# A change to a kernel

A Trainium2 kernel in Tile. Each change is traced through the code before it is run; then its result is given, and at the end why.

## The inputs

From the reference program:

~~~python
D_MODEL = 1024
BATCH = 1
SEQ = 256
DEPTH = 2
DEC_BATCH = 8
DEC_SEQ = 8
PAST_LEN = 2048
PAGE_SIZE = 128
N_MIXERS = 2
N_LRU = (DEPTH + 1) // 2
N_RWKV = DEPTH // 2
D_RNN = D_MODEL
LRU_BLOCKS = 4
LRU_BLOCK_W = D_RNN // LRU_BLOCKS
CONV_W = 4
RG_C = 8.0
HEAD_SIZE = 64
RWKV_HEADS = D_MODEL // HEAD_SIZE
D_DECAY_LORA = 64
D_AAA_LORA = 64
D_MV_LORA = 32
D_GATE_LORA = 160
D_FF = 2816
FFN_RES = 0.5
N_MOD = 9
NORM_EPS = 1e-6
GN_EPS = HEAD_SIZE * 1e-5
kernel_name = 'hybrid_rglru_rwkv7_adaln_macaron_step'
~~~

The reference program's inputs, by name, type and shape:

~~~text
x_prompt: float32 [1, 256, 1024]
x_sample: float32 [8, 8, 1024]
state_lru_h: float32 [1, 8, 1024]
state_lru_conv: float32 [1, 8, 3, 1024]
state_rwkv_shift: float32 [1, 8, 1024]
state_rwkv_wkv: float32 [1, 8, 16, 64, 64]
c_prompt: float32 [1, 1024]
c_sample: float32 [8, 1024]
ada_w: float32 [2, 1024, 9216]
ada_b: float32 [2, 9216]
ffn_w_in: float32 [2, 2, 1024, 5632]
ffn_w_out: float32 [2, 2, 2816, 1024]
lru_w_in: float32 [1, 1024, 2048]
lru_conv_w: float32 [1, 4, 1024]
lru_conv_b: float32 [1, 1024]
lru_gate_w: float32 [1, 4, 256, 512]
lru_gate_b: float32 [1, 4, 512]
lru_lambda: float32 [1, 1024]
lru_w_out: float32 [1, 1024, 1024]
rwkv_mu: float32 [1, 6, 1024]
rwkv_w_rkv: float32 [1, 3, 1024, 1024]
rwkv_w_o: float32 [1, 1024, 1024]
rwkv_w0: float32 [1, 1024]
rwkv_w1: float32 [1, 1024, 64]
rwkv_w2: float32 [1, 64, 1024]
rwkv_a0: float32 [1, 1024]
rwkv_a1: float32 [1, 1024, 64]
rwkv_a2: float32 [1, 64, 1024]
rwkv_v0: float32 [0, 1024]
rwkv_v1: float32 [0, 1024, 32]
rwkv_v2: float32 [0, 32, 1024]
rwkv_g1: float32 [1, 1024, 160]
rwkv_g2: float32 [1, 160, 1024]
rwkv_k_k: float32 [1, 1024]
rwkv_k_a: float32 [1, 1024]
rwkv_r_k: float32 [1, 16, 64]
rwkv_ln_w: float32 [1, 1024]
rwkv_ln_b: float32 [1, 1024]
final_gain: float32 [1024]
~~~

## The kernel

This version passes the check below. Parts that the changes do not touch are left out, as marked.

~~~python
from contextlib import ExitStack
import numpy as np
import concourse.bass as bass
import concourse.tile as tile
from concourse import mybir
from concourse._compat import with_exitstack
F32 = mybir.dt.float32
F32R = mybir.dt.float32r
AF = mybir.ActivationFunctionType
ALU = mybir.AluOpType
PSUM = bass.MemoryType.PSUM
DRAM = bass.MemoryType.DRAM
D = 1024
NT = D // 128
TP, NB, TS = 256, 8, 8
T = TP + NB * TS
NC = T + 10
# ... lines 18 to 24 left out
VECS = ["conv_b", "cw0", "cw1", "cw2", "cw3", "gb_r", "gb_i", "lam",
        "mu0", "mu1", "mu2", "mu3", "mu4", "mu5", "w0", "a0", "k_k", "k_a", "r_k", "ln_w", "ln_b", "gain"]
V = {n: i for i, n in enumerate(VECS)}
class Weights:
# ... lines 29 to 32 left out
    def _load(self):
        i = self.loaded
        ap, _, n = self.blocks[i]
# ... lines 36 to 39 left out
    def _make(self):
        i = self.made
        _, split, n = self.blocks[i]
        if split:
            raw = self.raw.pop(i)
            hi = self.split_p.tile([128, 1024], F32R, tag="hi", name="hi")
            lo = self.split_p.tile([128, 1024], F32R, tag="lo", name="lo")
            self.nc.scalar.copy(out=hi[:, :n], in_=raw[:, :n])
            self.nc.vector.tensor_tensor(out=lo[:, :n], in0=raw[:, :n], in1=hi.bitcast(F32)[:, :n], op=ALU.subtract)
            self.ready[i] = (hi, lo)
# ... lines 50 to 64 left out
    def take(self, n):
        self._run(self.pos + n)
        out = [self.ready.pop(self.pos + j) for j in range(n)]
        return out
    def drop(self, n):
        for j in range(n):
            self.raw.pop(self.pos + j, None)
        self.pos += n
@with_exitstack
def trunk_kernel(ctx: ExitStack, tc: tile.TileContext, I: dict, O: dict, upto=99):
    nc = tc.nc
    const = ctx.enter_context(tc.tile_pool(name="const", bufs=1))
    big = ctx.enter_context(tc.tile_pool(name="big", bufs=1))
    rawp = ctx.enter_context(tc.tile_pool(name="rawp", bufs=N_RAW))
    splp = ctx.enter_context(tc.tile_pool(name="splp", bufs=N_SPLIT))
    stat = ctx.enter_context(tc.tile_pool(name="stat", bufs=1))
    X = [big.tile([128, NT, T], F32, tag="x", name="x")]
    mod = const.tile([128, 18, NT, 10], F32, name="mod")
    adab = const.tile([128, 18, NT], F32, name="adab")
    vec = const.tile([128, len(VECS), NT], F32, name="vec")
    cls = const.tile([128, NT], F32, name="cls")
    ncls = const.tile([128, NT], F32, name="ncls")
    eye = const.tile([128, 128], F32, name="eye")
    ones = const.tile([128, 128], F32, name="ones")
    sct = const.tile([128, NT, 32], F32, name="sct")
# ... lines 90 to 95 stand in the diff
        return ap.rearrange("p (b t) -> p b t", t=TS)
    def bc(ap):
        return ap.rearrange("p (b u) -> p b u", u=1).to_broadcast([128, NB, TS])
    def mm3(ps, n, w, rhs, k0, nk, first, last):
        wh, wl = w
        xh, xl = rhs
        for k in range(nk):
            a, b = wh[:, k * 128:k * 128 + 128], wl[:, k * 128:k * 128 + 128]
            st, sp = first and k == 0, last and k == nk - 1
            nc.tensor.matmul(ps[:, :n], a, xh[:, k0 + k, :n], start=st, stop=False)
            nc.tensor.matmul(ps[:, :n], a, xl[:, k0 + k, :n], start=False, stop=False)
            nc.tensor.matmul(ps[:, :n], b, xh[:, k0 + k, :n], start=False, stop=sp)
    class Ada:
# ... lines 109 to 120 left out
        def finish(self):
# ... lines 122 to 129 left out
            bias = adab[:, m:m + 2].rearrange("p m (h c u) -> p (m h) c u", h=2, u=1)
            for c in range(4):
                nc.vector.tensor_tensor(
                    out=dst[:, q0:q1, c, 0:9], in0=tr[:, c, q0:q1, 0:9],
                    in1=bias[:, q0:q1, c, :].to_broadcast([128, q1 - q0, 9]), op=ALU.add)
            for h in self.halves:
                kind = (m + h) % 9
                if kind in (1, 4, 7, 5):
                    nc.vector.tensor_scalar(mod[:, m + h], mod[:, m + h], 1.0, None, op0=ALU.add)
                elif kind in (2, 8):
                    nc.vector.tensor_scalar(mod[:, m + h], mod[:, m + h], 0.5, 0.5, op0=ALU.mult, op1=ALU.add)
    class Norm:
        def __init__(self, sc=None, sh=None):
            self.sc, self.sh = sc, sh
            if sc is not None:
                self.xh = big.tile([128, NT, NC], F32R, tag="xh", name="xh")
                self.xl = big.tile([128, NT, NC], F32R, tag="xl", name="xl")
        def shift_cols(self):
            src = mod[:, self.sh]
            nc.scalar.copy(out=self.xh[:, :, T:NC], in_=src)
            nc.vector.tensor_tensor(out=self.xl[:, :, T:NC], in0=src, in1=self.xh.bitcast(F32)[:, :, T:NC], op=ALU.subtract)
        def scale(self, i):
            sc = mod[:, self.sc, i]
            xh, xl = self.xh, self.xl
            xhf = xh.bitcast(F32)
            nc.scalar.activation(out=xh[:, i, 0:TP], in_=X[0][:, i, 0:TP], func=AF.Copy, scale=sc[:, 0:1])
            nc.vector.scalar_tensor_tensor(out=xl[:, i, 0:TP], in0=X[0][:, i, 0:TP], scalar=sc[:, 0:1],
                                           in1=xhf[:, i, 0:TP], op0=ALU.mult, op1=ALU.subtract)
# ... lines 158 to 168 left out
        def tile(self, i):
            if self.sc is not None:
                if i == 0:
                    self.shift_cols()
                self.scale(i)
            self.stats(i)
        def finish(self, psum, tag="ada"):
# ... lines 176 to 186 left out
    items = []
    st = {}
    def item(blocks, fn):
        items.append((blocks, fn))
    def ada_items(p, halves=(0, 1)):
        out = []
        for k in range(NT):
            for h in halves:
                def fn(w, k=k, h=h):
                    if (k, h) == (0, halves[0]):
                        st["ada", p] = Ada(p, halves, stat, st["psum"])
                    st["ada", p].step(w[0], k, h)
                out.append(([(I["ada_w"][p, k, h], False, 1024)], fn))
        out.append(([], None))
        out.append(([], lambda w: st["ada", p].finish()))
        return out
    def ffn_items(l, s, gm, nxt):
# ... lines 204 to 206 left out
        def start(w):
            es = st[key, "es"] = ExitStack()
            hid = es.enter_context(tc.tile_pool(name=f"hid{l}{s}", bufs=1))
            st[key, "tmp"] = es.enter_context(tc.tile_pool(name=f"fft{l}{s}", bufs=2))
            ps = st["psum"] = es.enter_context(tc.tile_pool(name=f"ffps{l}{s}", bufs=1, space=PSUM))
# ... lines 212 to 215 left out
        def gate(w, j):
            psum, tmp, n = st["psum"], st[key, "tmp"], st["norm"]
            pg = psum.tile([128, 512], F32, tag="mm", bufs=5, name="pg")
            mm3(pg, NC, w[0], (n.xh, n.xl), 0, NT, True, True)
            sg = tmp.tile([128, 10], F32, tag="sg", name="sg")
# ... lines 221 to 226 left out
        def up(w, j):
            psum, tmp, n = st["psum"], st[key, "tmp"], st["norm"]
            g = st[key, "g"]
            pu = psum.tile([128, 512], F32, tag="mm", bufs=5, name="pu")
# ... lines 231 to 264 left out
    def lru_items(nxt):
        out = []
        L = {}
        def seg(t):
            return t[:, 0:TP + 3], t[:, TP + 3:CW].rearrange("p (b t) -> p b t", t=TS + 3)
        def start(w):
            es = L["es"] = ExitStack()
            P = L["p"] = es.enter_context(tc.tile_pool(name="lru", bufs=1))
            L["t"] = es.enter_context(tc.tile_pool(name="lrut", bufs=2))
            st["psum"] = es.enter_context(tc.tile_pool(name="lrups", bufs=1, space=PSUM))
# ... lines 275 to 281 left out
                L[n] = P.tile([128, NT, T], dt, name="L" + n)
            st["norm"].finish(st["psum"])
        out.append(([], start))
        def rec(w, i):
            psum, tmp, n = st["psum"], L["t"], st["norm"]
# ... lines 287 to 312 left out
        def gates(w, n):
            psum, tmp = st["psum"], L["t"]
            wh, wl = w[0]
            for s in range(2):
                i = 2 * n + s
                for g, dst, b in ((0, "r", "gb_r"), (1, "a", "gb_i")):
                    ps = psum.tile([128, 512], F32, tag="mm", bufs=5, name="pgt")
                    for k in range(2):
                        c = k * 512 + g * 256 + s * 128
                        hi, lo = wh[:, c:c + 128], wl[:, c:c + 128]
                        xh, xl = L["xch"][:, 2 * n + k], L["xcl"][:, 2 * n + k]
# ... lines 324 to 328 left out
        def recur(w, n):
            tmp = L["t"]
# ... lines 331 to 342 left out
            for i in ii:
                a, u = L["a"][:, i], L["xc"][:, i]
                nc.vector.tensor_tensor(out=u, in0=u, in1=th[i], op=ALU.mult)
                a0, u0 = s3(a[:, TP:T])[:, :, 0], s3(u[:, TP:T])[:, :, 0]
# ... lines 347 to 356 left out
        def gate(w, i):
            psum, tmp, n = st["psum"], L["t"], st["norm"]
# ... lines 359 to 366 left out
        def mix(i0, i1):
            tmp = L["t"]
# ... lines 369 to 384 left out
            ps = st["psum"].tile([128, 512], F32, tag="mm", bufs=5, name="po")
# ... lines 386 to 390 left out
        for m in range(NT):
            out.append(([(I["lru_out"][m], True, 1024)], lambda w, m=m: outm(w, m)))
        return out
    def final(w):
        es = ExitStack()
        ps = es.enter_context(tc.tile_pool(name="fps", bufs=1, space=PSUM))
        fp = es.enter_context(tc.tile_pool(name="fin", bufs=1))
# ... lines 398 to 403 left out
        es.close()
    def rwkv_items(nxt):
        out = []
        R = {}
        C5 = 5
        def it(fn, blocks=()):
            out.append((list(blocks), fn))
        def c5(ap):
            return ap.rearrange("p (c t) -> p c t", t=64)
        def start(w):
            st["adatag"] = "p7"
            es = R["es"] = ExitStack()
            P = R["p"] = es.enter_context(tc.tile_pool(name="rw", bufs=1))
            R["dram"] = es.enter_context(tc.tile_pool(name="rwd", bufs=1, space=DRAM))
            st["psum"] = es.enter_context(tc.tile_pool(name="rwps", bufs=1, space=PSUM))
            for n, sh in (("mask", [128, 2, 128]), ("bones", [128, 128]), ("sel", [128, 64]), ("reset", [128, T]),
                          ("shift", [128, NT, NB])):
                R[n] = P.tile(sh, F32, name="c_" + n)
                nc.scalar.dma_start(out=R[n], in_=I[n])
            R["h"] = P.tile([128, NT, T], F32, tag="h", name="h")
            R["d"] = P.tile([128, NT, T], F32, tag="d", name="d")
            R["AR"] = P.tile([128, NT, C5, 2, 64], F32, name="AR")
            R["MP"] = P.tile([128, 64, 2, 64], F32, name="MP")
            R["MS"] = P.tile([128, 16, 2, 64], F32, name="MS")
            R["bv"] = P.tile([128, NT, T], F32, name="bv")
            R["zwa"] = P.tile([128, 2, T], F32, name="zwa")
            R["sg"] = P.tile([128, 2, T], F32, name="sg")
            R["PC"] = P.tile([128, NT, 12], F32, name="PC")
            R["nd2"] = P.tile([64, NT, C5, 2], F32, name="nd2")
            R["nsh"] = P.tile([128, NT, 9], F32, name="nsh")
            R["gneps"] = P.tile([128, 1], F32, name="gneps")
            nc.gpsimd.memset(R["gneps"], GN_EPS)
            nc.gpsimd.memset(R["zwa"], 0.0)
            nc.gpsimd.memset(R["sg"], 0.0)
            st["norm"].finish(st["psum"], "p0")
        it(start)
        def hd(w, i):
# ... lines 441 to 443 left out
            nc.scalar.activation(out=h[:, 0:TP], in_=h[:, 0:TP], func=AF.Identity, scale=sc[:, 0:1], bias=sh[:, 0:1])
            hs, ds = s3(h[:, TP:T]), s3(d[:, TP:T])
            nc.vector.tensor_tensor(out=hs, in0=hs, in1=bc(sc[:, 1:9]), op=ALU.mult)
            nc.vector.tensor_tensor(out=hs, in0=hs, in1=bc(sh[:, 1:9]), op=ALU.add)
            nc.vector.tensor_tensor(out=d[:, 1:TP], in0=h[:, 0:TP - 1], in1=h[:, 1:TP], op=ALU.subtract)
            nc.gpsimd.tensor_scalar(d[:, 0:1], h[:, 0:1], -1.0, None, op0=ALU.mult)
            nc.gpsimd.tensor_tensor(out=ds[:, :, 1:], in0=hs[:, :, 0:TS - 1], in1=hs[:, :, 1:], op=ALU.subtract)
            nc.gpsimd.tensor_tensor(out=ds[:, :, 0], in0=R["shift"][:, i], in1=hs[:, :, 0], op=ALU.subtract)
            nc.gpsimd.tensor_copy(out=R["nsh"][:, i, 0:1], in_=h[:, TP - 1:TP])
            nc.gpsimd.tensor_copy(out=R["nsh"][:, i, 1:9], in_=hs[:, :, TS - 1])
            if i == NT - 1:
# ... lines 455 to 506 stand in the diff
            return ps
# ... lines 508 to 525 stand in the diff
            for t in R["Dp"]:
                nc.gpsimd.memset(t[64:128, :, 0], 0.0)
                nc.gpsimd.memset(t[0:64, :, 1], 0.0)
            R["Dt"] = [P.tile([128, 4, C5, 128], F32, tag=n, name="Dt") for n in ("h", "d")]
            R["Mp"] = R["dram"].tile([64, 64, 64], F32, name="Mp")
            R["Ms"] = R["dram"].tile([16, 64, 64], F32, name="Ms")
        it(prep_start)
        def prep(w, i):
            tp, psum = R["tp"], st["psum"]
            AR = R["AR"][:, i]
            MP, MS = R["MP"][:, 8 * i:8 * i + 8], R["MS"][:, 2 * i:2 * i + 2]
            k, r = AR[:, :, 0, :], AR[:, :, 1, :]
            Dp = R["Dp"][i % 2]
            w2a2 = w[0]
            zw = psum.tile([128, 512], F32, tag="p2", name="zw")
            nc.tensor.matmul(zw[:, :T], w2a2[:, :128], R["zwa"][:, 0], start=True, stop=True)
            za = psum.tile([128, 512], F32, tag="p3", name="za")
# ... lines 543 to 550 stand in the diff
            sq = tp.tile([128, T], F32, tag="sq", bufs=1, name="sqk")
            nc.scalar.activation(out=c5(kk[:, 0]), in_=k, func=AF.Copy, scale=v("k_k", i))
            nc.scalar.activation(out=c5(sq), in_=k, func=AF.Square, scale=v("k_k", i))
            Pd = tp.tile([128, 4 * 65 + NB * 9], F32, tag="Pd", bufs=1, name="Pd")
            Pp = Pd[:, 0:260].rearrange("p (c t) -> p c t", t=65)
            Ps = Pd[:, 260:].rearrange("p (b t) -> p b t", t=9)
            nc.gpsimd.memset(Pp[:, :, 0], 1.0)
            nc.gpsimd.memset(Ps[:, :, 0], 1.0)
            nc.scalar.activation(out=Pp[:, :, 1:], in_=c5(L[:, 0:TP]), func=AF.Exp, scale=-DECAY)
            nc.scalar.activation(out=Ps[:, :, 1:], in_=s3(L[:, TP:T]), func=AF.Exp, scale=-DECAY)
            nc.scalar.activation(out=ap[:, 1], in_=L, func=AF.Exp, scale=DECAY)
# ... lines 562 to 570 stand in the diff
                s = slice(64 * h, 64 * h + 64)
                nc.vector.tensor_tensor(out=Dp[s, :, h].rearrange("p c e t -> p e c t"),
                                        in0=kk[s].rearrange("p e (c t) -> p e c t", t=64),
                                        in1=ap[s].rearrange("p e (c t) -> p e c t", t=64), op=ALU.mult)
            nc.vector.tensor_tensor(out=k[:, 0:4], in0=c5(kk[:, 0, 0:TP]), in1=Pp[:, :, 0:64], op=ALU.mult)
            nc.vector.tensor_tensor(out=s3(k[:, 4]), in0=s3(kk[:, 0, TP:T]), in1=Ps[:, :, 0:TS], op=ALU.mult)
            nc.vector.tensor_tensor(out=r[:, 0:4], in0=r[:, 0:4], in1=Pp[:, :, 1:], op=ALU.mult)
            nc.vector.tensor_tensor(out=s3(r[:, 4]), in0=s3(r[:, 4]), in1=Ps[:, :, 1:], op=ALU.mult)
            pn = psum.tile([128, 512], F32, tag="p2", name="pn")
            for c in range(C5):
                nc.tensor.matmul(pn[0:64, c * 64:c * 64 + 64], sq[:, c * 64:c * 64 + 64], R["sel"], start=True, stop=True)
            pb = psum.tile([128, 512], F32, tag="p3", name="pb")
# ... lines 583 to 589 stand in the diff
                for c in range(c0, c1):
                    for h in range(2):
                        nc.tensor.matmul(g[:, c - c0, h], Dp[:, c, h].rearrange("p e t -> p (e t)"),
                                         AR[:, c].rearrange("p e t -> p (e t)"), start=True, stop=True)
                m = R["mask"][:, 0 if n < 2 else 1]
                nn = 2 * (c1 - c0)
                o = MP[:, 4 * n:4 * n + 4] if n < 2 else MS
                nc.vector.tensor_tensor(out=o.rearrange("p m e t -> p m (e t)"),
                                        in0=g[:, 0:c1 - c0].rearrange("p c h t -> p (c h) t"),
                                        in1=m.rearrange("p (u t) -> p u t", u=1).to_broadcast([128, nn, 128]), op=ALU.mult)
            nd = nd2.rearrange("p c (h u) -> p (c h) u", u=1)
            for o, d, n0, n1, dst in ((MP, R["Mp"], 0, 8, 8 * i), (MS, R["Ms"], 8, 10, 2 * i)):
# ... lines 602 to 605 left out
            for n, (c0, c1) in enumerate(((0, 4), (4, 5))):
                dt = psum.tile([128, 4, 128], F32, tag=f"p{6 + n}", name="dt")
                for c in range(c0, c1):
                    for h in range(2):
                        nc.tensor.matmul(dt[:, c - c0], Dp[:, c, h].rearrange("p e t -> p (e t)"), eye, start=(h == 0), stop=(h == 1))
                nc.scalar.copy(out=Dt[:, c0:c1], in_=dt[:, 0:c1 - c0])
        for i in range(NT):
            it(lambda w, i=i: prep(w, i), [(I["w2a2"][i], False, 128)])
        def solve(N, X, tm, n):
# ... lines 615 to 617 left out
            for q in range(n - 1, 0, -1):
# ... lines 619 to 621 left out
                nc.vector.tensor_tensor(out=X[:, 0:q, q:n], in0=X[:, 0:q, q:n], in1=t, op=ALU.add)
        def diag(d, n, b):
            return d[:, n * b:n * b + n, n * b:n * b + n]
        def invert_s(w):
            R["es_prep"].close()
            tp = R["sp"] = R["es"].enter_context(tc.tile_pool(name="smp", bufs=1))
            for n, sh in (("tokm", [128, NB]), ("exa", [128, 2, 64]), ("exr", [128, 2, 64])):
                R[n] = tp.tile(sh, F32, name="c_" + n)
                nc.scalar.dma_start(out=R[n], in_=I[n])
            es = R["es_inv"] = ExitStack()
            ti = R["ti"] = es.enter_context(tc.tile_pool(name="inv", bufs=1))
# ... lines 633 to 641 left out
        def invert_p(w):
# ... lines 643 to 655 left out
            nc.sync.dma_start(out=R["MP"][0:64, :, 0], in_=R["Mp"].rearrange("m s t -> s m t"))
# ... lines 657 to 663 left out
        it(invert_s)
        it(invert_p)
        def vproj_all(w, i):
            ps = proj(w, 2, i)
            nc.scalar.copy(out=R["v"][:, i], in_=ps[:, :T])
        def v_start(w):
            R["v"] = big.tile([128, NT, T], F32, tag="x", name="v")
        def v_tok(w, i):
            psum = st["psum"]
            if i == 0:
                R["UV"] = [big.tile([128, 4, C5, 2, 64], F32, tag=n, name="UV") for n in ("xh", "xl")]
                for u in R["UV"]:
                    nc.gpsimd.memset(u[0:64], 0.0)
            vv = R["v"][:, i]
            uv = R["UV"][i // 4][64:128, i % 4]
            for n, (c0, c1) in enumerate(((0, 4), (4, 5))):
                vt = psum.tile([128, 4, 128], F32, tag=f"p{6 + n}", name="vt")
                for c in range(c0, c1):
                    nc.tensor.matmul(vt[64:128, c - c0], vv[:, c * 64:c * 64 + 64], eye, start=True, stop=True)
                nc.scalar.copy(out=uv[:, c0:c1].rearrange("p c h v -> p c (h v)"), in_=vt[64:128, 0:c1 - c0])
            nc.vector.tensor_tensor(out=R["bv"][:, i], in0=R["bv"][:, i], in1=vv, op=ALU.mult)
        it(v_start)
        for i in range(NT):
            it(lambda w, i=i: vproj_all(w, i), [(I["rkv"][2, i], True, 1024)])
        for i in range(NT):
            it(lambda w, i=i: v_tok(w, i))
        def double(w):
            psum, MP = st["psum"], R["MP"]
            z = psum.tile([128, 16, 32], F32, tag="p2", name="z")
            y = psum.tile([128, 16, 32], F32, tag="p3", name="x01")
            for j in range(16):
                for q in range(4):
                    m = 16 * q + j
                    nc.tensor.matmul(z[32 * q:32 * q + 32, j], MP[0:32, m, 0, 32:64], R["X0T"][m // 32][:, m % 32],
# ... lines 698 to 702 left out
                    s = slice(32 * q, 32 * q + 32)
                    nc.tensor.matmul(y[s, j], zs[s, j], R["XD"][s, j], start=True, stop=True)
            for q in range(4):
                nc.vector.tensor_copy(out=MP[0:32, 16 * q:16 * q + 16, 0, 32:64], in_=y[32 * q:32 * q + 32])
        def reload(w):
# ... lines 708 to 713 stand in the diff
            tp, psum = R["sp"], st["psum"]
            AR, M = R["AR"][:, i, 4], R["MS"][:, 2 * i:2 * i + 2]
            uv, dt = uvd(i)
            S0 = w[0].rearrange("p (b h v) -> p b h v", b=NB, h=2)
            ars = tp.tile([128, 4, 2, 16], F32, tag="ars", bufs=2, name="ars")
            nc.gpsimd.tensor_copy(out=ars.rearrange("p b e t -> p e b t"), in_=AR.rearrange("p e (b t) -> p e b t", t=16))
            p1 = psum.tile([128, 2, 128], F32, tag="p0", name="p1")
            for b in range(NB):
                q, r = b // 4, 32 * (b % 4)
                nc.tensor.matmul(p1[r:r + 32, q], ars[:, b // 2].rearrange("p e t -> p (e t)"), S0[:, b].rearrange("p h v -> p (h v)"), start=True, stop=True)
            w1 = tp.tile([128, 2, 128], F32, tag="w1", bufs=2, name="w1")
            nc.scalar.copy(out=w1, in_=p1)
            pw = psum.tile([128, 2, 64], F32, tag="p1", name="pws")
            for q in range(2):
# ... lines 728 to 737 stand in the diff
            for h in range(2):
                o = py[64 * h:64 * h + 64]
                for q in range(2):
                    nc.tensor.matmul(o, w1[:, q, 64 * h:64 * h + 64], R["exr"][:, q], start=(q == 0), stop=False)
                nc.tensor.matmul(o, uv[:, 4, h], M[:, h, 1], start=False, stop=True)
            nc.scalar.copy(out=AR[:, 1], in_=py)
            pst = psum.tile([128, NB, 64], F32, tag="p4", name="pss")
            for h in range(2):
                s = slice(64 * h, 64 * h + 64)
                um = tp.tile([128, NB, 64], F32, tag="um", bufs=2, name="um")
                nc.gpsimd.tensor_tensor(out=um, in0=uv[:, 4, h:h + 1].to_broadcast([128, NB, 64]),
                                        in1=R["tokm"].rearrange("p (b u) -> p b u", u=1).to_broadcast([128, NB, 64]), op=ALU.mult)
                nc.tensor.matmul(pst[s].rearrange("p b v -> p (b v)"), dt[:, 4, s], um.rearrange("p b v -> p (b v)"), start=True, stop=True)
            so = tp.tile([128, NB, 64], F32, tag="um", bufs=2, name="so")
            for h in range(2):
                s = slice(64 * h, 64 * h + 64)
                nc.vector.tensor_tensor(out=so[s], in0=pst[s], in1=S0[s, :, h], op=ALU.add)
# ... lines 755 to 757 left out
        for i in range(NT):
            it(lambda w, i=i: smp(w, i), [(I["wkv"][i], False, 1024)])
        for k_, (bl, fn) in enumerate(ada_items(8)):
            it(fn, bl)
        it(double)
        def chunk_start(w):
            R["es_inv"].close()
            es = R["es_ch"] = ExitStack()
            tp = R["tc"] = es.enter_context(tc.tile_pool(name="chk", bufs=1))
            R["S"] = [tp.tile([128, NT, 2, 64], F32, name=f"S{b}") for b in range(2)]
            for s in R["S"]:
                nc.gpsimd.memset(s[0:64, :, 1], 0.0)
# ... lines 770 to 786 stand in the diff
            for j in range(4):
# ... lines 788 to 794 stand in the diff
            S, Sn = R["S"][c % 2], R["S"][(c + 1) % 2]
            ps = st["psum"].tile([128, 4, 64], F32, tag=f"p{4 + g}", name="pst")
            for j in range(4):
                i = 4 * g + j
                uv, dt = uvd(i)
                for h in range(2):
                    nc.tensor.matmul(ps[64 * h:64 * h + 64, j], dt[:, c, 64 * h:64 * h + 64], uv[:, c, h], start=True, stop=True)
            for h in range(2):
# ... lines 803 to 805 left out
                if c:
                    nc.vector.tensor_tensor(out=o, in0=ps[s], in1=S[s, 4 * g:4 * g + 4, h], op=ALU.add)
# ... lines 808 to 810 left out
        def ch_y(w, c, g):
            AR, M, S = R["AR"], R["MP"], R["S"][c % 2]
            if g == 0:
                R["py"] = st["psum"].tile([128, NT, 64], F32, tag="p6", name="py")
            ps = R["py"]
            for j in range(4):
                i = 4 * g + j
                uv, _ = uvd(i)
                for h in range(2):
                    o = ps[64 * h:64 * h + 64, i]
                    if c:
                        nc.tensor.matmul(o, S[:, i, h], AR[:, i, c, 1], start=True, stop=False)
                    nc.tensor.matmul(o, uv[:, c, h], M[:, 8 * i + 2 * c + h, 1], start=(c == 0), stop=True)
            if g == 1:
                nc.scalar.copy(out=AR[:, :, c, 1], in_=ps)
        def gn(w, c):
            tp, Y = R["tc"], R["AR"][:, :, c, 1]
            pm = st["psum"].tile([128, NT, 64], F32, tag="p7", name="pm")
            nc.tensor.matmul(pm, R["bones"], Y, start=True, stop=True)
            nc.vector.scalar_tensor_tensor(out=Y, in0=pm, scalar=-1.0 / 64, in1=Y, op0=ALU.mult, op1=ALU.add)
            t = tp.tile([128, NT, 64], F32, tag="gn", bufs=1, name="gn")
# ... lines 832 to 842 stand in the diff
        def wkv_out(w):
            S = R["S"][0]
            for h in range(2):
                s = slice(64 * h, 64 * h + 64)
                nc.scalar.dma_start(out=O["wkv_p"][s], in_=S[s, :, h])
            gn(w, 4)
            R["es_ch"].close()
            R["es_ch"] = ExitStack()
            R["tc"] = R["es_ch"].enter_context(tc.tile_pool(name="cmb", bufs=1))
            R["zh"] = R["p"].tile([128, NT, T], F32R, tag="h", name="zh")
            R["zl"] = R["p"].tile([128, NT, T], F32R, tag="d", name="zl")
        it(wkv_out)
        def comb(w, i):
            tp = R["tc"]
            pg = st["psum"].tile([128, 512], F32, tag=f"p{i % 2}", name="pg2")
            for e in range(2):
                nc.tensor.matmul(pg[:, :T], w[0][:, 128 * e:128 * e + 128], R["sg"][:, e], start=(e == 0), stop=(e == 1))
            z = tp.tile([128, T], F32, tag="z", bufs=2, name="z")
            nc.vector.scalar_tensor_tensor(out=c5(z), in0=R["AR"][:, i, :, 1], scalar=v("ln_w", i), in1=c5(R["bv"][:, i]),
                                           op0=ALU.mult, op1=ALU.add)
            nc.vector.scalar_tensor_tensor(out=z, in0=z, scalar=v("ln_b", i), in1=pg[:, :T], op0=ALU.add, op1=ALU.mult)
            nc.scalar.copy(out=R["zh"][:, i], in_=z)
            nc.vector.tensor_tensor(out=R["zl"][:, i], in0=z, in1=R["zh"].bitcast(F32)[:, i], op=ALU.subtract)
        for i in range(NT):
            it(lambda w, i=i: comb(w, i), [(I["g2"][i], False, 256)])
        def outm(w, m):
            if m == 0:
                st["norm"] = nxt()
            ps = st["psum"].tile([128, 512], F32, tag=f"p{2 + m % 4}", name="po")
            mm3(ps, T, w[0], (R["zh"], R["zl"]), 0, NT, True, True)
            residual(ps, m, 14, R["tc"])
            st["norm"].tile(m)
            if m == NT - 1:
                R["es_ch"].close()
                R["es"].close()
                st["adatag"] = "ada"
        for m in range(NT):
            it(lambda w, m=m: outm(w, m), [(I["wo"][m], True, 1024)])
        return out
    def interleave(a, fill, start, every):
        out, f = [], list(fill)
        for j, it in enumerate(a):
            out.append(it)
            if j >= start and (j - start) % every == 0 and f:
                out.append(f.pop(0))
        return out + f
    def load(w):
        es = st["es0"] = ExitStack()
        st["psum"] = es.enter_context(tc.tile_pool(name="ps0", bufs=1, space=PSUM))
        nc.scalar.dma_start(out=sct, in_=I["c"])
        nc.scalar.dma_start(out=eye, in_=I["eye"])
        nc.scalar.dma_start(out=adab, in_=I["ada_b"])
        nc.scalar.dma_start(out=X[0], in_=I["x"])
        nc.scalar.dma_start(out=vec, in_=I["vec"])
# ... lines 897 to 900 left out
    def lam(w):
        l = vec[:, V["lam"], :]
# ... lines 903 to 906 left out
        nc.scalar.activation(out=e, in_=ab, func=AF.Exp, scale=-1.0)
        nc.vector.tensor_scalar(s, e, 2.0, None, op0=ALU.add)
        nc.vector.reciprocal(out=s, in_=s)
        nc.vector.tensor_tensor(out=s, in0=s, in1=e, op=ALU.mult)
        nc.vector.tensor_tensor(out=q, in0=s, in1=s, op=ALU.mult)
        nc.vector.tensor_scalar(e, q, 1.0 / 17, 1.0 / 15, op0=ALU.mult, op1=ALU.add)
        for c in (13, 11, 9, 7, 5, 3, 1):
            nc.vector.tensor_tensor(out=e, in0=e, in1=q, op=ALU.mult)
            nc.vector.tensor_scalar(e, e, 1.0 / c, None, op0=ALU.add)
        nc.vector.tensor_tensor(out=e, in0=e, in1=s, op=ALU.mult)
        nc.vector.tensor_scalar(neg, neg, 0.0, None, op0=ALU.max)
# ... lines 918 to 923 stand in the diff
            n.scale(i)
    def shift0(w):
        st["norm"].shift_cols()
        st["es0"].close()
    def stats0(w):
# ... lines 929 to 932 left out
    a0, a1 = ada_items(0, (1,)), ada_items(0, (0,))
    items.extend(a0)
    item([], stats0)
    items.extend(a1[:2])
    item([], scale0)
    items.extend(a1[2:])
    item([], lam)
    item([], shift0)
    a, b = ffn_items(0, 0, 2, lambda: Norm(4, 3))
# ... lines 942 to 950 stand in the diff
        items.extend(interleave(a, ada_items(6), 2, 1))
        items.extend(b)
        items.extend(rwkv_items(lambda: Norm(16, 15)))
    if upto > 1:
        a, b = ffn_items(1, 1, 17, lambda: Norm())
        items.extend(a + b)
        item([], final)
    def dump(w):
        nc.sync.dma_start(out=O["x"], in_=X[0])
    if "x" in O:
        item([], dump)
    blocks = [b for bl, _ in items for b in bl]
    W = Weights(nc, rawp, N_RAW, splp, N_SPLIT, blocks)
    if True:
        for bl, fn in items:
            if fn is not None:
                fn(W.take(len(bl)))
            W.drop(len(bl))
def lay_inputs(i):
    A = {k: np.asarray(v) for k, v in i.items()}
    c = np.ascontiguousarray
    def feat(a):
        return c(a.reshape(a.shape[0], NT, 128).transpose(2, 1, 0))
    def blocks(w):
        k, m = w.shape
        return w.reshape(k // 128, 128, m // 128, 128).transpose(2, 1, 0, 3).reshape(m // 128, 128, k)
    R = {}
    R["x"] = feat(np.concatenate([A["x_prompt"][0], A["x_sample"].reshape(NB * TS, D)]))
    cc = np.concatenate([A["c_prompt"], A["c_sample"], np.zeros((32 - 9, D), np.float32)])
    R["c"] = feat(cc)
    w = np.concatenate([A["ada_w"][0], A["ada_w"][1]], axis=1)
    R["ada_w"] = c(w.reshape(NT, 128, 9, 2, 1024).transpose(2, 0, 3, 1, 4))
    R["ada_b"] = c(A["ada_b"].reshape(18, NT, 128).transpose(2, 0, 1))
    R["ffn_in"] = c(np.stack([np.stack([blocks(A["ffn_w_in"][l, s]) for s in range(2)]) for l in range(2)]))
    R["ffn_out"] = c(np.stack([np.stack([blocks(A["ffn_w_out"][l, s]) for s in range(2)]) for l in range(2)]))
    R["lru_in"] = c(blocks(A["lru_w_in"][0]))
    R["lru_out"] = c(blocks(A["lru_w_out"][0]))
    R["lru_gate"] = c(A["lru_gate_w"][0].reshape(4, 2, 128, 512).transpose(0, 2, 1, 3).reshape(4, 128, 1024))
    vecs = [A["lru_conv_b"][0]] + [A["lru_conv_w"][0, j] for j in range(4)]
    gb = A["lru_gate_b"][0]
    vecs += [gb[:, :256].reshape(-1), gb[:, 256:].reshape(-1), A["lru_lambda"][0]]
    vecs += [A["rwkv_mu"][0, j] for j in range(6)]
    vecs += [A["rwkv_w0"][0], A["rwkv_a0"][0], A["rwkv_k_k"][0], A["rwkv_k_a"][0], A["rwkv_r_k"][0].reshape(-1),
             A["rwkv_ln_w"][0], A["rwkv_ln_b"][0], A["final_gain"]]
    R["vec"] = c(np.stack(vecs).reshape(len(VECS), NT, 128).transpose(2, 0, 1))
    R["lru_h"] = feat(A["state_lru_h"][0])
    R["lru_conv"] = c(A["state_lru_conv"][0].reshape(NB, 3, NT, 128).transpose(3, 2, 0, 1))
# ... lines 998 to 1006 stand in the diff
    R["shift"] = feat(A["state_rwkv_shift"][0])
    wkv = np.zeros((NT, 2, 64, NB, 2, 64), np.float32)
    for h in range(2):
        wkv[:, h, :, :, h] = A["state_rwkv_wkv"][0].reshape(NB, NT, 2, 64, 64)[:, :, h].transpose(1, 3, 0, 2)
    R["wkv"] = wkv.reshape(NT, 128, 1024)
    R.update(constants())
    return R
def constants():
    f = np.float32
    s, t = np.arange(64)[:, None], np.arange(64)[None]
    same = s // TS == t // TS
    m = np.stack([np.concatenate([(s < t) & q, (s <= t) & q], 1) for q in (np.ones((64, 64), bool), same)], 1)
    R = {"mask": np.concatenate([m, m], 0).astype(f)}
    p = np.arange(128)
    R["bones"] = (p[:, None] // 64 == p[None] // 64).astype(f)
    R["sel"] = (p[:, None] // 64 == np.arange(64)[None]).astype(f)
    n = np.arange(T)
    first = np.where(n < TP, n % 64 == 0, (n - TP) % TS == 0)
    R["reset"] = np.ascontiguousarray(np.broadcast_to((~first).astype(f), (128, T)))
    R["tokm"] = (p[:, None] % 64 // TS == np.arange(NB)[None]).astype(f)
    ex = np.zeros((2, 128, 2, 64), f)
# ... lines 1028 to 1035 left out
def kernel(**inputs):
# ... lines 1037 to 1040 left out
    for name, a in lay_inputs(inputs).items():
        arrays[f"in_{name}"] = a
        ins[name] = nc.dram_tensor(f"in_{name}", a.shape, mybir.dt.from_np(a.dtype), kind="ExternalInput").ap()
    for name, shape in OUTS.items():
# ... lines 1045 to 1048 left out
    got = {name: np.asarray(r[f"out_{name}"]) for name in OUTS}
    def rows(a):
        return a.transpose(2, 1, 0).reshape(a.shape[2], D)
    y, h, sh = rows(got["y"]), rows(got["lru_h"]), rows(got["shift"])
    cv = got["conv"].transpose(2, 3, 1, 0).reshape(9, 3, D)
    wp = got["wkv_p"].reshape(2, 64, NT, 64).transpose(2, 0, 3, 1).reshape(1, 1, 16, 64, 64)
    ws = got["wkv_s"].reshape(2, 64, NT, NB, 64).transpose(3, 2, 0, 4, 1).reshape(1, NB, 16, 64, 64)
    out = (y[:TP].reshape(1, TP, D), y[TP:].reshape(NB, TS, D), h[:1][None], cv[:1][None], sh[:1][None], wp,
           h[1:][None], cv[1:][None], sh[1:][None], ws)
    return tuple(np.ascontiguousarray(o) for o in out)
~~~

## The check

Each version is built for the chip and then run in the instruction-level simulator with its race detector on. The run must end, and the outputs must be finite and agree with the reference within bounds. A version can fail by a data race, a semaphore race, a deadlock, NaN or inf, wrong values, a read of memory that it has not written, or a refusal by the build. The simulator fills memory that was never written with NaN and refuses most reads of bytes that still belong to an earlier tile. Tile gives a tile its slot at its first write; tiles of one tag take their slots in the order in which the code first writes them, while other ready work may be reordered; a deadlock over slots is found when the kernel is built. The race detector takes semaphore waits and drains, with what follows from them, as order. Queue order serves between TensorE's matmuls and transposes, except in the row-tile case below; on another engine it does not order a compute instruction's write after an earlier compute instruction's read, whatever the distance. It also counts as data races, when nothing orders them, two engines on one PSUM bank and 32-partition quadrant, reads included; two matmuls from different row tiles of one tiling mode into one bank and quadrant; and two Pool instructions in which different Q7 cores both read or both write the same 16 partitions, the cores being counted from each operand's start partition. A wait on an engine's compute instruction covers its earlier compute instructions. Most reads of SBUF or PSUM bytes last written under another tensor's name are refused, padding included.

## Change 1, to the kernel above

~~~diff
--- before.py
+++ after.py
@@ -90,6 +90,7 @@
     eps = const.tile([128, 1], F32, name="eps")
     rstd = const.tile([128, T], F32, name="rstd")
     acc = const.tile([128, T], F32, name="acc")
+    hv = const.tile([128, 3, NT], F32, name="hv")
     def v(name, i):
         return vec[:, V[name], i:i + 1]
     def s3(ap):
@@ -455,52 +456,48 @@
                 nc.scalar.dma_start(out=O["shift"], in_=R["nsh"])
                 R["xd"] = R["dram"].tile([128, NT, T], F32, name="x_dram")
                 nc.scalar.dma_start(out=R["xd"], in_=X[0])
+        def xm(j, i, o):
+            nc.vector.scalar_tensor_tensor(out=o, in0=R["d"][:, i], scalar=v(f"mu{j}", i), in1=R["h"][:, i],
+                                           op0=ALU.mult, op1=ALU.add)
+        def part(i, j, o):
+            t = R["t1"].tile([128, T], F32, tag="xm", bufs=4, name="xm")
+            xm(j, i, t)
+            nc.scalar.copy(out=o[0][:, i], in_=t)
+            nc.vector.tensor_tensor(out=o[1][:, i], in0=t, in1=o[0].bitcast(F32)[:, i], op=ALU.subtract)
+        def pair(pool, tags):
+            return tuple(pool.tile([128, NT, T], F32R, tag=n, name="xm" + n) for n in tags)
+        def lora_start(w):
+            R["es_1"] = ExitStack()
+            R["t1"] = R["es_1"].enter_context(tc.tile_pool(name="mix", bufs=1))
+            R["xm", 1] = pair(big, ("xh", "xl"))
+            R["lw"] = R["t1"].tile([128, NT, 288], F32, name="lw")
+            nc.scalar.dma_start(out=R["lw"], in_=I["lora1"])
+        it(lora_start)
+        def lora(w, i):
+            if i == 0:
+                R["ps_l"] = [st["psum"].tile([128, 512], F32, tag=f"p{n}", name="ps_l") for n in (2, 3, 4)]
+            pw, pa, pb = R["ps_l"]
+            lw = R["lw"][:, i]
+            kw = dict(start=(i == 0), stop=(i == NT - 1))
+            for j, o, c0, c1 in ((3, pw[0:64], 0, 64), (4, pw[64:128], 64, 128), (5, pa, 128, 256), (5, pb[0:32], 256, 288)):
+                if c0 < 256:
+                    t = R["t1"].tile([128, T], F32, tag="xm", bufs=4, name="xm")
+                    xm(j, i, t)
+                nc.tensor.matmul(o[:, :T], lw[:, c0:c1], t, **kw)
+            part(i, 1, R["xm", 1])
+            if i == NT - 1:
+                nc.scalar.activation(out=R["zwa"][0:64, 0], in_=pw[0:64, :T], func=AF.Tanh)
+                nc.scalar.copy(out=R["zwa"][64:128, 1], in_=pw[64:128, :T])
+                nc.scalar.activation(out=R["sg"][:, 0], in_=pa[:, :T], func=AF.Sigmoid)
+                nc.scalar.activation(out=R["sg"][0:32, 1], in_=pb[0:32, :T], func=AF.Sigmoid)
         ada7 = ada_items(7)
         for i in range(NT):
             it(lambda w, i=i: hd(w, i))
-        for bl, fn in ada7[:8]:
+            it(lambda w, i=i: lora(w, i))
+            for bl, fn in ada7[2 * i:2 * i + 2]:
+                it(fn, bl)
+        for bl, fn in ada7[16:]:
             it(fn, bl)
-        def xm(j, i, o):
-            nc.vector.scalar_tensor_tensor(out=o, in0=R["d"][:, i], scalar=v(f"mu{j}", i), in1=R["h"][:, i],
-                                           op0=ALU.mult, op1=ALU.add)
-        def lora1(w):
-            wa = w[0].rearrange("p (k c) -> p k c", c=128)
-            with ExitStack() as es:
-                tmp = es.enter_context(tc.tile_pool(name="lo1", bufs=2))
-                ps = st["psum"].tile([128, 512], F32, tag="p1", name="ps_wa")
-                for i in range(NT):
-                    for e, j in ((0, 3), (1, 4)):
-                        t = tmp.tile([128, T], F32, tag="xm", name="xm")
-                        xm(j, i, t)
-                        nc.tensor.matmul(ps[64 * e:64 * e + 64, :T], wa[:, i, 64 * e:64 * e + 64], t,
-                                         start=(i == 0), stop=(i == NT - 1))
-                nc.scalar.activation(out=R["zwa"][0:64, 0], in_=ps[0:64, :T], func=AF.Tanh)
-                nc.scalar.copy(out=R["zwa"][64:128, 1], in_=ps[64:128, :T])
-        it(lora1, [(I["w1a1"], False, 1024)])
-        def lora_g(w):
-            ga, gb = w[0].rearrange("p (k c) -> p k c", c=128), w[1][:, :256].rearrange("p (k c) -> p k c", c=32)
-            with ExitStack() as es:
-                tmp = es.enter_context(tc.tile_pool(name="log", bufs=2))
-                pa = st["psum"].tile([128, 512], F32, tag="p0", name="ps_ga")
-                pb = st["psum"].tile([128, 512], F32, tag="p1", name="ps_gb")
-                for i in range(NT):
-                    t = tmp.tile([128, T], F32, tag="xm", name="xm")
-                    xm(5, i, t)
-                    nc.tensor.matmul(pa[:, :T], ga[:, i], t, start=(i == 0), stop=(i == NT - 1))
-                    nc.tensor.matmul(pb[0:32, :T], gb[:, i], t, start=(i == 0), stop=(i == NT - 1))
-                nc.scalar.activation(out=R["sg"][:, 0], in_=pa[:, :T], func=AF.Sigmoid)
-                nc.scalar.activation(out=R["sg"][0:32, 1], in_=pb[0:32, :T], func=AF.Sigmoid)
-        def make_xm(w, j):
-            xh = big.tile([128, NT, T], F32R, tag="xh", name="xmh")
-            xl = big.tile([128, NT, T], F32R, tag="xl", name="xml")
-            R["xm", j] = (xh, xl)
-            with ExitStack() as es:
-                tmp = es.enter_context(tc.tile_pool(name=f"mx{j}", bufs=2))
-                for i in range(NT):
-                    t = tmp.tile([128, T], F32, tag="xm", name="xm")
-                    xm(j, i, t)
-                    nc.scalar.copy(out=xh[:, i], in_=t)
-                    nc.vector.tensor_tensor(out=xl[:, i], in0=t, in1=xh.bitcast(F32)[:, i], op=ALU.subtract)
         def proj(w, j, i):
             ps = st["psum"].tile([128, 512], F32, tag=f"p{i % 2}", name="ps_p")
             mm3(ps, T, w[0], R["xm", j], 0, NT, True, True)
@@ -508,18 +505,20 @@
         def proj_rk(w, j, i):
             ps = proj(w, j, i)
             nc.scalar.copy(out=R["AR"][:, i, :, 1 - j, :], in_=c5(ps[:, :T]))
-        it(lambda w: make_xm(w, 1))
-        for i in range(NT):
-            it(lambda w, i=i: proj_rk(w, 1, i), [(I["rkv"][1, i], True, 1024)])
-        for bl, fn in ada7[8:]:
-            it(fn, bl)
-        it(lora_g, [(I["g1"][:, :1024], False, 1024), (I["g1"][:, 1024:], False, 256)])
-        it(lambda w: make_xm(w, 0))
-        for i in range(NT):
-            it(lambda w, i=i: proj_rk(w, 0, i), [(I["rkv"][0, i], True, 1024)])
-        it(lambda w: make_xm(w, 2))
+            if j == 1:
+                if i == 0:
+                    R["xm", 0] = pair(R["t1"], ("rh", "rl"))
+                part(i, 0, R["xm", 0])
+            else:
+                if i == 0:
+                    R["xm", 2] = pair(big, ("xh", "xl"))
+                part(i, 2, R["xm", 2])
+        for j in (1, 0):
+            for i in range(NT):
+                it(lambda w, j=j, i=i: proj_rk(w, j, i), [(I["rkv"][j, i], True, 1024)])
         def prep_start(w):
             P = R["p"]
+            R["es_1"].close()
             es = R["es_prep"] = ExitStack()
             R["tp"] = es.enter_context(tc.tile_pool(name="prep", bufs=1))
             R["Dp"] = [R["tp"].tile([128, C5, 2, 2, 64], F32, name=f"Dp{b}") for b in range(2)]
@@ -543,8 +542,9 @@
             nc.tensor.matmul(za[:, :T], w2a2[:, :128], R["zwa"][:, 1], start=True, stop=True)
             L = tp.tile([128, T], F32, tag="L", bufs=1, name="L")
             a = tp.tile([128, T], F32, tag="a", bufs=1, name="a")
-            nc.scalar.activation(out=L, in_=zw[:, :T], func=AF.Sigmoid, bias=v("w0", i))
-            nc.scalar.activation(out=a, in_=za[:, :T], func=AF.Sigmoid, bias=v("a0", i))
+            nc.scalar.activation(out=L, in_=zw[:, :T], func=AF.Tanh, scale=0.5, bias=hv[:, 0, i:i + 1])
+            nc.scalar.activation(out=a, in_=za[:, :T], func=AF.Tanh, scale=0.5, bias=hv[:, 1, i:i + 1])
+            nc.vector.tensor_scalar(L, L, 0.5, 0.5, op0=ALU.mult, op1=ALU.add)
             nc.vector.tensor_tensor_scan(L, R["reset"], L, 0.0, op0=ALU.mult, op1=ALU.add)
             kk = tp.tile([128, 2, T], F32, tag="kk", bufs=1, name="kk")
             ap = tp.tile([128, 2, T], F32, tag="ap", bufs=1, name="ap")
@@ -562,9 +562,9 @@
             nc.gpsimd.tensor_copy(out=R["PC"][:, i, 0:4], in_=Pp[:, :, 64])
             nc.gpsimd.tensor_copy(out=R["PC"][:, i, 4:12], in_=Ps[:, :, 8])
             t = kk[:, 1]
-            nc.vector.tensor_scalar(t, a, 1.0, v("k_a", i), op0=ALU.subtract, op1=ALU.mult)
+            nc.vector.tensor_scalar(t, a, 1.0, hv[:, 2, i:i + 1], op0=ALU.subtract, op1=ALU.mult)
             nc.vector.scalar_tensor_tensor(out=c5(t), in0=c5(t), scalar=1.0, in1=k, op0=ALU.add, op1=ALU.mult)
-            nc.vector.tensor_tensor(out=ap[:, 0], in0=a, in1=ap[:, 1], op=ALU.mult)
+            nc.vector.scalar_tensor_tensor(out=ap[:, 0], in0=a, scalar=1.0, in1=ap[:, 1], op0=ALU.add, op1=ALU.mult)
             pr = tp.tile([128, T], F32, tag="L", bufs=1, name="pr")
             nc.vector.scalar_tensor_tensor(out=c5(pr), in0=r, scalar=v("r_k", i), in1=c5(t), op0=ALU.mult, op1=ALU.mult)
             for h in range(2):
@@ -583,7 +583,7 @@
             nc.tensor.matmul(pb[:, :T], R["bones"], pr, start=True, stop=True)
             nc.scalar.copy(out=R["bv"][:, i], in_=pb[:, :T])
             nd2 = R["nd2"][:, i]
-            nc.vector.tensor_scalar(nd2, c5(pn[0:64, :T])[:, :, 0:2], 1e-24, -1.0, op0=ALU.max, op1=ALU.mult)
+            nc.vector.tensor_scalar(nd2, c5(pn[0:64, :T])[:, :, 0:2], 1e-24, -2.0, op0=ALU.max, op1=ALU.mult)
             nc.vector.reciprocal(out=nd2, in_=nd2)
             for n, (c0, c1) in enumerate(((0, 2), (2, 4), (4, 5))):
                 g = psum.tile([128, 2, 2, 128], F32, tag=f"p{4 + n % 2}", name="g")
@@ -708,6 +708,16 @@
             X[0] = big.tile([128, NT, T], F32, tag="x", name="x")
             nc.scalar.dma_start(out=X[0], in_=R["xd"])
         it(reload)
+        def w0(w, i):
+            uv = R["UV"][i // 4][:, i % 4]
+            ps = st["psum"].tile([128, 4, 2, 64], F32, tag=f"p{4 + i % 2}", name="pw0")
+            for c in range(4):
+                for h in range(2):
+                    nc.tensor.matmul(ps[0:64, c, h], R["MP"][:, 8 * i + 2 * c + h, 0], uv[:, c, h], start=True, stop=True)
+            nc.scalar.copy(out=uv[0:64, 0:4], in_=ps[0:64])
+            nc.gpsimd.memset(R["MP"][64:128, 8 * i:8 * i + 8, 0], 0.0)
+        for i in range(NT):
+            it(lambda w, i=i: w0(w, i))
         def uvd(i):
             return R["UV"][i // 4][:, i % 4], R["Dt"][i // 4][:, i % 4]
         def smp(w, i):
@@ -728,10 +738,11 @@
                 nc.tensor.matmul(pw[0:64].rearrange("p h v -> p (h v)"), R["exa"][:, q], w1[:, q], start=(q == 0), stop=False)
             for h in range(2):
                 nc.tensor.matmul(pw[0:64, h], M[:, h, 0], uv[:, 4, h], start=False, stop=(h == 1))
+            nc.gpsimd.memset(M[64:128, :, 0], 0.0)
             nc.scalar.copy(out=uv[0:64, 4], in_=pw[0:64])
             pu = psum.tile([128, 2, 64], F32, tag="p2", name="pus")
             for h in range(2):
-                nc.tensor.matmul(pu[0:64, h], M[0:64, h, 0], uv[0:64, 4, h], start=True, stop=True)
+                nc.tensor.matmul(pu[0:64, h], M[:, h, 0], uv[:, 4, h], start=True, stop=True)
             nd = R["nd2"][:, i, 4].rearrange("p (h u) -> p h u", u=1).to_broadcast([64, 2, 64])
             nc.vector.tensor_tensor(out=uv[0:64, 4], in0=pu[0:64], in1=nd, op=ALU.mult)
             py = psum.tile([128, 64], F32, tag="p6", name="pys")
@@ -770,17 +781,13 @@
                 nc.gpsimd.memset(s[64:128, :, 0], 0.0)
         it(chunk_start)
         def ch_w(w, c, g):
-            AR, M, S = R["AR"], R["MP"], R["S"][c % 2]
+            AR, S = R["AR"], R["S"][c % 2]
             ps = st["psum"].tile([128, 4, 128], F32, tag=f"p{g}", name="pw")
             for j in range(4):
                 i = 4 * g + j
-                uv, _ = uvd(i)
-                if c:
-                    nc.tensor.matmul(ps[0:64, j], AR[:, i, c, 0], S[:, i].rearrange("p h v -> p (h v)"), start=True, stop=False)
-                for h in range(2):
-                    nc.tensor.matmul(ps[0:64, j, 64 * h:64 * h + 64], M[:, 8 * i + 2 * c + h, 0], uv[:, c, h],
-                                     start=(c == 0), stop=(c == 0 or h == 1))
-            nc.scalar.copy(out=R["UV"][g][0:64, :, c].rearrange("p i h v -> p i (h v)"), in_=ps[0:64])
+                nc.tensor.matmul(ps[0:64, j], AR[:, i, c, 0], S[:, i].rearrange("p h v -> p (h v)"), start=True, stop=True)
+            u = R["UV"][g][0:64, :, c].rearrange("p i h v -> p i (h v)")
+            nc.vector.tensor_tensor(out=u, in0=ps[0:64], in1=u, op=ALU.add)
         def ch_u(w, c, g):
             M = R["MP"]
             ps = st["psum"].tile([128, 4, 2, 64], F32, tag=f"p{2 + g}", name="pu")
@@ -788,7 +795,7 @@
                 i = 4 * g + j
                 uv, _ = uvd(i)
                 for h in range(2):
-                    nc.tensor.matmul(ps[0:64, j, h], M[0:64, 8 * i + 2 * c + h, 0], uv[0:64, c, h], start=True, stop=True)
+                    nc.tensor.matmul(ps[0:64, j, h], M[:, 8 * i + 2 * c + h, 0], uv[:, c, h], start=True, stop=True)
             nd = R["nd2"][:, 4 * g:4 * g + 4, c].rearrange("p i (h u) -> p i h u", u=1).to_broadcast([64, 4, 2, 64])
             nc.vector.tensor_tensor(out=R["UV"][g][0:64, :, c], in0=ps[0:64], in1=nd, op=ALU.mult)
         def ch_s(w, c, g):
@@ -832,11 +839,18 @@
             nc.scalar.activation(out=t, in_=Y, func=AF.Square)
             pv = st["psum"].tile([128, NT, 64], F32, tag="p7", name="pv")
             nc.tensor.matmul(pv, R["bones"], t, start=True, stop=True)
-            nc.scalar.activation(out=t, in_=pv, func=AF.Sqrt, scale=1.0 / 64, bias=R["gneps"])
-            nc.vector.reciprocal(out=t, in_=t)
+            nc.scalar.activation(out=t, in_=pv, func=AF.Identity, scale=1.0 / 64, bias=R["gneps"])
+            r = tp.tile([128, NT, 64], F32, tag="gr", name="gr")
+            q = tp.tile([128, NT, 64], F32, tag="gq", name="gq")
+            nc.scalar.activation(out=r, in_=t, func=AF.Ln)
+            nc.scalar.activation(out=r, in_=r, func=AF.Exp, scale=-0.5)
+            nc.scalar.activation(out=q, in_=r, func=AF.Square)
+            nc.gpsimd.tensor_tensor(out=t, in0=t, in1=q, op=ALU.mult)
+            nc.gpsimd.tensor_scalar(t, t, -0.5, 1.5, op0=ALU.mult, op1=ALU.add)
+            nc.gpsimd.tensor_tensor(out=t, in0=t, in1=r, op=ALU.mult)
             nc.vector.tensor_tensor(out=Y, in0=Y, in1=t, op=ALU.mult)
         for c in range(4):
-            for f in (ch_w, ch_u, ch_s, ch_y):
+            for f in (ch_w, ch_u, ch_s, ch_y)[(c == 0):]:
                 for g in range(2):
                     it(lambda w, f=f, c=c, g=g: f(w, c, g))
             it(lambda w, c=c: gn(w, c))
@@ -918,6 +932,8 @@
         nc.vector.scalar_tensor_tensor(out=neg, in0=e, scalar=2.0, in1=neg, op0=ALU.mult, op1=ALU.add)
         nc.vector.tensor_scalar(cls, neg, -8.0, None, op0=ALU.mult)
         nc.vector.tensor_scalar(ncls, neg, 8.0, None, op0=ALU.mult)
+        for j, n in enumerate(("w0", "a0", "k_a")):
+            nc.vector.tensor_scalar(hv[:, j], vec[:, V[n]], 0.5, None, op0=ALU.mult)
     def scale0(w):
         n = st["norm"]
         for i in range(NT):
@@ -942,9 +958,9 @@
     items.extend(interleave(a, ada_items(1) + ada_items(2), 2, 1))
     items.extend(b)
     lru = lru_items(lambda: Norm(7, 6))
-    items.extend(interleave(lru, ada_items(3), 9, 1))
+    items.extend(interleave(lru, ada_items(3) + ada_items(4) + ada_items(5), 1, 1))
     a, b = ffn_items(0, 1, 8, lambda: Norm(10, 9))
-    items.extend(interleave(a, ada_items(4) + ada_items(5), 2, 1))
+    items.extend(a)
     items.extend(b)
     if upto > 0:
         a, b = ffn_items(1, 0, 11, lambda: Norm())
@@ -998,9 +1014,7 @@
     R["eye"] = np.eye(128, dtype=np.float32)
     R["rkv"] = c(np.stack([blocks(A["rwkv_w_rkv"][0, j]) for j in range(3)]))
     R["wo"] = c(blocks(A["rwkv_w_o"][0]))
-    R["w1a1"] = c(np.concatenate([A["rwkv_w1"][0], A["rwkv_a1"][0]], 1).reshape(NT, 128, 128).transpose(1, 0, 2).reshape(128, 1024))
-    g1 = A["rwkv_g1"][0].reshape(NT, 128, 160).transpose(1, 0, 2)
-    R["g1"] = c(np.concatenate([g1[:, :, :128].reshape(128, 1024), g1[:, :, 128:].reshape(128, 256)], 1))
+    R["lora1"] = c(np.concatenate([A["rwkv_w1"][0], A["rwkv_a1"][0], A["rwkv_g1"][0]], 1).reshape(NT, 128, 288).transpose(1, 0, 2))
     R["w2a2"] = c(np.concatenate([A["rwkv_w2"][0], A["rwkv_a2"][0]], 0).reshape(128, NT, 128).transpose(1, 0, 2))
     g2 = np.concatenate([A["rwkv_g2"][0], np.zeros((96, D), np.float32)], 0)
     R["g2"] = c(g2.reshape(2, 128, NT, 128).transpose(2, 1, 0, 3).reshape(NT, 128, 256))
~~~

### Trace

1. Hunks in order.
 - `hv`: a new const tile [128,3,8], 96 bytes per partition.
 - `lora1`, `lora_g` and `make_xm` go. `part`, `pair`, `lora_start` and `lora` come, with pool `mix`, PSUM tags p2, p3, p4 and big tags xh, xl. `ada7` is spread over the eight `hd` trips.
 - `proj_rk` now also builds the next mix; `prep_start` closes `es_1`.
 - Prep: Tanh replaces Sigmoid, `hv` scalars are used, and `nd2` uses -2.0.
 - `w0` is added on p4/p5 with a memset of `R["MP"][64:128, 8 * i:8 * i + 8, 0]`; `smp` and `ch_u` matmuls widen to K=128.
 - `ch_w` keeps only the state product and adds `u`, and is skipped for c=0.
 - `gn` uses Ln, Exp and one correction step on Pool.
 - `lam` fills `hv`.
 - `ada_items(4)` and `ada_items(5)` join `ada_items(3)` in the `lru` interleave.
 - Host: `lora1` [128,8,288].

2. Does `hv` have a writer before its first read? `lam` writes `hv[:, j]` for j=0,1,2 from `vec`, in the first phase, under its own name; prep reads much later. The [128,1] fp32 slices suit ScalarE bias and VectorE scalar operands. Closed.

3. `lora` by hand. At i=0, `ps_l` takes p2, p3, p4. Rows j=3 and j=4 write `pw[0:64]` and `pw[64:128]`: one bank, quadrants 0-1 and 2-3. The Trainium skill's PSUM page says `first_mm` clears the bank only over the quadrants written, so the two groups do not clear each other. `pa` and `pb[0:32]` have other banks. For c0=256, `t` is still the j=5 tile. At i=3 no start or stop is set; at i=7 stop is set and the four activations follow. `hd(i)` writes h and d before `lora(i)`, and Tile supplies the waits. The `zwa` and `sg` halves left unwritten are memset in `start`. Closed.

4. Do the mixes lose a slot? xm1 sits in big xh/xl, filled at i=0..7. In `proj_rk(1, i)`, `part(i, 0, ...)` fills rh/rl in `mix`. In `proj_rk(0, 0)` the new xh/xl pair is first written after all eight projections that read xm1, so its release depends only on earlier code. xm2 is complete after i=7 and `vproj_all` reads it before UV takes xh/xl. h and d are last read by `part(7, 2)`, before Dt takes those tags in prep. `es_1` closes after its last user. No cycle.

5. Space in that phase: `mix` holds lw 9216 + xm 4*1280=5120 + rh, rl 2*10240=20480, so 34816 bytes. The removed pools held 2560, and the later prep pool holds about 20500 beside the same `rw` pool. `rw` is near 101600, big 31360, const near 12000. That makes about 180000 bytes before `rawp`, `splp` and `stat`, whose counts are left out, against about 208 KiB. The total cannot be formed, so this is a risk only.

6. Prep algebra. Sigmoid(x) = 0.5 + 0.5*tanh(x/2), with scale 0.5 and bias w0/2. `L` is mapped back by 0.5, 0.5. For k: (tanh-1)*(k_a/2) equals (sigmoid-1)*k_a. `ap[:, 0]` is (tanh+1)*ap1, twice the old value, and `nd2` becomes -1/(2*max), half the old. The doubled side meets U, which carries `nd2`, in M rows 0..63 and in Dt; the product is unchanged. The 602-605 lines use `nd` on the same matrices. Values hold.

7. `w0` with i=0: p4, [128,4,2,64] is 2048 bytes, one bank. `uv[0:64]` is zero from `v_tok`, so the product is the value part only. MP rows 0..63 are finite after the reload in `invert_p`, so zero times them is zero. The copy then fills `uv[0:64, 0:4]`, and the memset clears `MP[64:128, 8 * i:8 * i + 8, 0]` after the matmuls read it. Is chunk 4 harmed? No: `0:4` excludes it, so `smp` still finds zeros there. `ch_u` at c=1 uses K=128; rows 64..127 of M are zero against finite v. At c=0 `ch_w` is skipped and U holds the precomputed W. For c=1..3 `ps + u` restores the old sum. `double` touches only rows 0:32. Closed.

8. `gn`: r = t^-0.5, then r*(1.5 - 0.5*t*r*r), with t positive through `gneps`. Three Pool instructions work on SBUF only, each on all 128 partitions, and dependencies get waits. `gr` and `gq` add 4096 bytes in `chk`. Closed.

9. Interleave of `lru`. Each `ada_items(p)` returns 16 steps, a None and a finish: 18. Three give 54 items. `interleave(lru, ..., 1, 1)` inserts one after each item j=1..len-1, and `return out + f` appends the remainder after the last `lru` item. Is `lru` at least 55 long? The printed functions are start 1, `rec` with index i (8), `gates` n (4), `recur` n (4), `gate` i (8), `mix` over ranges (at most 8) and `outm` 8: 33 to 41, with some loop lines left out. So 32 to 40 fills are placed, and 14 to 22 remain after `outm(7)`, plus one directly behind it.

10. What do the leftovers touch? The first step of a group does `st["ada", p] = Ada(p, halves, stat, st["psum"])`, and `st["psum"]` is still `lrups`, entered in `L["es"]`. The next pool comes only in the `start` of `ffn_items(0, 1, ...)`, later in `items`. Where does `L["es"]` close? The lines after `po` in `outm` are left out; the rwkv `outm` shows its shape, closing `R["es"]` at m == NT-1. The old call, 18 items from j=9, ended at j=26, inside the life of the pool. FFN lists are split into `a` and `b`, so leftovers fall between them. With 54 items, ada 5 (steps 37 to 54) asks for PSUM tiles from a pool that appears already closed.

11. Does anything else order it wrongly? Ada 3 finishes by j=18, before `outm` needs mod 6 and 7. Ada 4 and 5 precede the second FFN in program order, so mod 8..11 would be ready if their tiles could be allocated.

12. Weighing: the numerics, waits and banks all close. What stays open are the leftover ada items allocating after the last `outm`, which follows from the printed counts except for the unseen closing line, and the 34816-byte `mix` pool beside `rw`. Both would stop the version while it is built. The forecast is a refusal by the build.

Verdict before the run: the build refuses it (chance of passing: 36 in 100).

### Result

The version was refused by the build.

~~~text
AssertionError: assertion failed: !self.released
  line 1061, in kernel: trunk_kernel(tc, ins, outs)
  line 983, in trunk_kernel: fn(W.take(len(bl)))
  line 202, in <lambda>: out.append(([], lambda w: st["ada", p].finish()))
  line 125, in finish: tr = self.psum.tile([128, 4, 4, 32], F32, tag=st.get("adatag", "ada"), name="ada_tr")
~~~

## Trying a fix

Step 10 named the fault: with 54 fills, `Ada.finish` asks for `ada_tr` from its stored `self.psum` after release, hence `!self.released` at line 125. The close likely stands in `outm(7)`. Each `outm` allocates `po` there, so every fill must precede the last one.

~~~diff
--- before.py
+++ after.py
@@ -959,5 +959,6 @@
     items.extend(b)
     lru = lru_items(lambda: Norm(7, 6))
-    items.extend(interleave(lru, ada_items(3) + ada_items(4) + ada_items(5), 1, 1))
+    items.extend(interleave(lru[:-1], ada_items(3) + ada_items(4) + ada_items(5), 1, 1))
+    items.append(lru[-1])
     a, b = ffn_items(0, 1, 8, lambda: Norm(10, 9))
     items.extend(a)
~~~

All 54 fills now run after `start` opens `lrups` and before `outm(7)`, whose own `po` tile proves the pool is still open. Mod 6 to 11 still precede their readers, and the block list follows `items`, so the weights stay matched. The remaining risk lies in what this build never reached: the 34816 bytes of `mix` beside `rw`, the early Ada 7 steps, and the new Pool memsets. A pass is somewhat more likely than not. Chance of passing: 66 in 100.

The patched version was refused by the build.

~~~text
ValueError: Not enough space for pool "mix" with 34 kb per partition, max_allocated=0 in MemoryType.SB. There was 25.25 kb per partition left
  Pool allocated at kernel.py:471
  line 1062, in kernel: trunk_kernel(tc, ins, outs)
~~~

### A second try, on top of the first

The first fault is gone, and one that it hid now shows; step 5 called it a risk. The message gives `mix`, opened at line 471, 34 kb per partition with 25.25 kb left. The change's `lora_start` and `proj_rk` fill it: `lw` 8*288*4 = 9216 bytes, four `xm` of 1280, and `rh` and `rl` of 10240 each, 34816 bytes, exactly 34 kb. A repair must free 8.75 kb. `R["bv"]` holds 10240 bytes in `rw` but is first written in `prep`, after the last `lora` matmul has read `lw`. Giving `lw` that slot takes 9 kb out of `mix` and adds nothing to `rw`, while all mixes and buffers stay. Reloading `lw` per trip would save only 6912 bytes and need fewer `xm` buffers as well.

~~~diff
--- before.py
+++ after.py
@@ -427,5 +427,4 @@
             R["MP"] = P.tile([128, 64, 2, 64], F32, name="MP")
             R["MS"] = P.tile([128, 16, 2, 64], F32, name="MS")
-            R["bv"] = P.tile([128, NT, T], F32, name="bv")
             R["zwa"] = P.tile([128, 2, T], F32, name="zwa")
             R["sg"] = P.tile([128, 2, T], F32, name="sg")
@@ -471,5 +470,5 @@
             R["t1"] = R["es_1"].enter_context(tc.tile_pool(name="mix", bufs=1))
             R["xm", 1] = pair(big, ("xh", "xl"))
-            R["lw"] = R["t1"].tile([128, NT, 288], F32, name="lw")
+            R["lw"] = R["p"].tile([128, NT, 288], F32, tag="bv", name="lw")
             nc.scalar.dma_start(out=R["lw"], in_=I["lora1"])
         it(lora_start)
@@ -520,4 +519,5 @@
             P = R["p"]
             R["es_1"].close()
+            R["bv"] = P.tile([128, NT, T], F32, tag="bv", name="bv")
             es = R["es_prep"] = ExitStack()
             R["tp"] = es.enter_context(tc.tile_pool(name="prep", bufs=1))
~~~

`mix` falls to 5120 + 20480 = 25600 bytes, 25.0 kb against 25.25 kb left. The shared slot follows the pattern of tags `h` and `d`: `lw` is written and read before the first write of `bv`, so no wait runs backwards. What remains is narrow space: `chk` has grown by 4096 bytes beside `smp`, printed tiles of both near 22.6 kB, with some lines left out. The new memsets and `w0` have not run either. A pass is moderately likely. Chance of passing: 66 in 100.

The patched version passed the check.

The run confirms both repairs under this check: all fills finish before the pool is released, and `mix` fits. The patch was not run on a chip. It cures both faults and keeps all three groups in the LRU list. Fills that find no slot now run together before `outm(7)`, so some spreading is given up. That `outm(7)` closes the pool remains a guess at left-out lines, and no hunk was tested alone.

## Why change 1 failed

`Ada` receives its pool once, as `st["psum"]`, in the group's first step. The first message gives the rule that decides the case: a released pool gives no tile. Before the change, 18 fills from j=9 ended at j=26, within the pool's life.

The second fault is one of space: a pool must fit whole beside all pools still open, so a tile that dies early is better placed in a slot that one of them holds idle. Before the change each small mix pool held 2560 bytes and the lora weights came through `Weights`, so no pool of this size was opened beside `rw` in this phase.

On a chip. The build refuses this version, so no program exists and nothing reaches a chip.

The trace in hindsight. The forecast of a refusal by the build was right. Steps 9 and 10 decided it, and their counts hold: 18 entries per group, 54 fills, and the old call ending at 9+17 = j=26. The length of the LRU list and the closing rest on left-out lines. Step 10 blamed ada 5 (steps 37 to 54); the message shows only a `finish`, and with 37 LRU items or fewer group 4's, fill 36, would come first. Step 5 had the second fault as a risk: its sum of 34816 bytes was exact, and the second run showed that it did not fit. In the patched version `lw` takes the slot of `bv`, which leaves 25600 bytes in `mix`.

To carry over. When filler items are moved into another phase's list, count the fills against the slots before the item that closes the pool they captured, since appended leftovers run after it. Where a space total cannot be formed, look for large tiles whose last use comes before the first write of another tile in an open pool, since the two can share a slot.
